# A change to a kernel

A Trainium2 kernel in Tile for eight cores. Each change is traced through the code before it is run; then its result is given, and at the end why.

## The inputs

From the reference program:

~~~python
D_MODEL = 1024
BATCH = 1
SEQ = 512
DEPTH = 2
CHUNK = 64
N_MIXERS = 3
Q_BLOCK = 128
EPS = 1e-6
ROPE_THETA = 10000.0
NEG = -1e30
H_A = 16
DH_A = 64
H_IDX = 8
D_IDX = 64
D_IDX_ROPE = 32
TOPK_MAX = 256
T5_BUCKETS = 32
T5_MAX_DIST = 128
A_IN = 3 * H_A * DH_A + H_IDX * D_IDX + D_IDX + H_IDX
H_B = 16
Q_LORA = 256
KV_LORA = 128
QK_NOPE = 64
QK_ROPE = 32
V_DIM = 64
B_DOWN = Q_LORA + KV_LORA + QK_ROPE
H_C = 16
DH_C = 64
LEFT_CHUNKS = 8
REL_MAX_PAST = 128
REL_SPAN = REL_MAX_PAST + CHUNK
D_FF = 2816
CONV_W = 3
N_A = (DEPTH + 2) // N_MIXERS
N_B = (DEPTH + 1) // N_MIXERS
N_C = DEPTH // N_MIXERS
kernel_name = 'hybrid_chunk_causal_dsa_mla_band_convffn'
_drawn_inputs = setup_float32
def setup_float32(seed: int = 0) -> dict:
    key = jax.random.key(0)
    ks = iter(jax.random.split(key, 32))
    f32 = jnp.float32
    def dense(shape, fan_in):
        return jax.random.normal(next(ks), shape, f32) * fan_in ** -0.5
    def gain(shape):
        return 1.0 + 0.05 * jax.random.normal(next(ks), shape, f32)
    def small(shape, s):
        return s * jax.random.normal(next(ks), shape, f32)
    return {
        'x': jax.random.normal(next(ks), (BATCH, SEQ, D_MODEL), f32),
        'norm_mix': gain((DEPTH, D_MODEL)),
        'norm_ffn': gain((DEPTH, D_MODEL)),
        't5_bias': small((T5_BUCKETS, H_A), 0.5),
        'a_w_in': dense((N_A, D_MODEL, A_IN), D_MODEL),
        'a_q_norm': gain((N_A, DH_A)),
        'a_k_norm': gain((N_A, DH_A)),
        'a_kidx_norm': gain((N_A, D_IDX)),
        'a_w_out': dense((N_A, H_A * DH_A, D_MODEL), H_A * DH_A),
        'b_w_down': dense((N_B, D_MODEL, B_DOWN), D_MODEL),
        'b_q_a_norm': gain((N_B, Q_LORA)),
        'b_kv_a_norm': gain((N_B, KV_LORA)),
        'b_w_uq': dense((N_B, Q_LORA, H_B * (QK_NOPE + QK_ROPE)), Q_LORA),
        'b_w_ukv': dense((N_B, KV_LORA, H_B * (QK_NOPE + V_DIM)), KV_LORA),
        'b_q_norm': gain((N_B, QK_NOPE + QK_ROPE)),
        'b_k_norm': gain((N_B, QK_NOPE + QK_ROPE)),
        'b_w_out': dense((N_B, H_B * V_DIM, D_MODEL), H_B * V_DIM),
        'c_w_in': dense((N_C, D_MODEL, 3 * H_C * DH_C), D_MODEL),
        'c_q_norm': gain((N_C, DH_C)),
        'c_k_norm': gain((N_C, DH_C)),
        'c_rel_bias': small((N_C, H_C, REL_SPAN), 0.5),
        'c_w_out': dense((N_C, H_C * DH_C, D_MODEL), H_C * DH_C),
        'f_w_up': dense((DEPTH, D_MODEL, 2 * D_FF), D_MODEL),
        'f_conv_w': dense((DEPTH, CONV_W, 2 * D_FF), CONV_W),
        'f_conv_b': small((DEPTH, 2 * D_FF), 0.01),
        'f_w_down': dense((DEPTH, D_FF, D_MODEL), D_FF),
    }
def setup_float32(seed=0):
    import zlib
    import numpy as np
    out = dict(_drawn_inputs(seed))
    spreads = {}
    factors = {'a_q_norm': 5.39,
     'a_k_norm': 5.29,
     'b_q_a_norm': 8.0,
     'b_kv_a_norm': 5.328,
     'b_q_norm': 8.0,
     'b_k_norm': 8.0,
     'f_conv_b': 5.37}
    for name, (base, spread) in spreads.items():
        noise = np.random.default_rng([zlib.crc32(name.encode()), seed]).standard_normal(out[name].shape)
        drawn = base * np.exp(spread * noise) if base else spread * noise
        out[name] = __import__('jax').numpy.asarray(drawn.astype(out[name].dtype))
    for name, factor in factors.items():
        out[name] = (out[name] * factor).astype(out[name].dtype)
    return out
def setup_inputs():
    return {k: jnp.asarray(v).astype(jnp.bfloat16) for k, v in setup_float32(0).items()}
~~~

## The kernel

This version passes the check below. Parts that the changes do not touch are left out, as marked.

~~~python
import numpy as np
import ml_dtypes
from concourse import bass, mybir
F32 = mybir.dt.float32
F16 = mybir.dt.float16
BF = mybir.dt.bfloat16
ALU = mybir.AluOpType
AF = mybir.ActivationFunctionType
AX = mybir.AxisListType
EPS = 1e-6
NEG = -1e30
G = [list(range(8))]
FFB = ((0, 128), (128, 128), (256, 96))
def input_shard_spec():
    return {
        "x": (None, ("core_a", "core_b"), None),
        "f_w_down": (None, ("core_a", "core_b", "hbm"), None),
    }
TAGS = {
    "f_up1": "f_up0", "f_dn1": "f_dn0", "f_cv1": "f_cv0", "pTb": "w_idx", "ya0": "w_idx", "ya1": "w_q", "ya2": "w_q2",
    "a_wo0": "w_k", "a_wo1": "w_v", "b_wo0": "w_k", "b_wo1": "w_v", "b_wd": "biasT", "x3": "x1",
    "h_all0_0": "w_q", "h_all0_1": "w_q2", "h_all1_0": "w_q", "h_all1_1": "w_q2", "act1": "act0",
    "rcv0": "k_all", "rcv1": "k_all",
    "part0_0": "qbd", "part0_1": "xt_f", "part1_0": "qbd", "part1_1": "xt_f",
    "rk_all": "xt_h", "sqn": "xt_l", "sqr": "xt_q", "qab": "xo_f", "qf": "xo_f", "qh": "xo_q", "oaT": "qro",
    "ckv_all": "ki_all", "kr_all": "xohl", "xh2": "xh1", "xh3": "xh1", "hT1_0": "hT0_0", "hT1_1": "hT0_1",
    "ukT": "acc", "qn": "S", "xT2": "W", "ckrow": "qiT", "oTb": "oT", "y0": "k_mine", "y1": "v_mine", "msk2": "oh", "sqk": "rl3",
}
def _rope_table():
    inv = 1.0 / (10000.0 ** (np.arange(0, 32, 2, dtype=np.float32) / np.float32(32)))
    ang = np.arange(512, dtype=np.float32)[:, None] * inv[None, :].astype(np.float32)
    c, s = np.cos(ang), np.sin(ang)
    return np.concatenate([c, c, -s, s], 1).astype(np.float32)
def _bucket_onehot():
    rel = np.arange(1024) - 511
    n = np.abs(rel)
    edges = np.array([8, 12, 16, 23, 32, 46, 64, 91])
    large = 7 + (n[:, None] >= edges[None, :]).sum(1)
    b = np.where(rel > 0, 16, 0) + np.where(n < 8, n, large)
    oh = np.zeros((32, 1024), np.float32)
    oh[b, np.arange(1024)] = 1
    return oh.astype(ml_dtypes.bfloat16)
def _rope_t():
    t = _rope_table()
    d = np.arange(128) % 32
    return np.stack([t[:, :32].T[d], t[:, 32:].T[d]], 1).astype(np.float32)
def _head(g, m):
    return 4 * (g // 2) + g % 2 + 2 * m
def _sel_k():
    s = np.zeros((128, 8, 48), np.float32)
    for q in range(128):
        for hp in range(8):
            s[q, hp, [2 * hp + q // 64, 32 + 2 * hp + q // 64]] = 1
    return s.reshape(128, 384)
def _sel_r():
    s = np.zeros((48, 8, 128), np.float16)
    for hp in range(8):
        for q in range(128):
            h = _head(hp, q // 64)
            s[[h, 32 + h], hp, q] = 1
    return s.reshape(48, 1024)
def kernel(tc, ins, outs):
# ... lines 63 to 81 left out
    with (
# ... lines 83 to 85 left out
        tc.tile_pool(name="dram", bufs=1, space=bass.MemoryType.DRAM) as dpool,
        tc.manual_schedule(engines={mybir.EngineType.SP}),
    ):
        dma = nc.sync.dma_start
        def PS(shape, dt=F32, name="ps"):
            return psum.tile(shape, dt, tag="ps", name=name)
        def warm(n, pin=None):
            for _ in range(n):
                m = nc.tensor.matmul(hot[:], wz[:, 0:128], wz[:], start=True, stop=True)
                if pin is not None:
                    behind(m, pin)
        def T(shape, dt, name):
            return sb.tile(shape, dt, name=name, tag=TAGS.get(name, name))
        def WK(shape, dt, tag, bufs=1, name=None):
            return wk.tile(shape, dt, tag=tag, bufs=bufs, name=name or tag)
        def after(a, b):
            tc.add_manual_dep(a.ins, b.ins.name, mybir.DependencyInfo(mybir.DependencyClass.Sync, mybir.DependencyReason.DATA), reason="order")
        def behind(a, b):
            tc.add_manual_dep(a.ins, b.ins.name, mybir.DependencyInfo(mybir.DependencyClass.NoSync, mybir.DependencyReason.DATA), reason="order")
        def gather(pairs, rep, sems=None):
            with tc.collective(replica_groups=G, shared_outs=[d for d, _ in pairs], sems=len(pairs)) as cc:
                ns = [cc.remote_dma_broadcast_einops(d, s, remote_sem=cc.sems[i], repeat=rep) for i, (d, s) in enumerate(pairs)]
                for i, (d, _) in enumerate(pairs):
                    cc.wait_inc(cc.sems[i], ns[i], acquire=[d])
        odd_a = nc.scalar.partition_id() % 2
# ... lines 111 to 114 left out
        dma(out=cey[:], in_=c_eye[:, :])
        a_w = ins["a_w_in"][0].rearrange("(p k) c -> p k c", k=8)
        w_idx = T([128, 8, 584], BF, "w_idx")
        g_mix = T([128, 8], BF, "g_mix")
        for k0, k1 in ((0, 3), (3, 6), (6, 8)):
            dma(out=w_idx[:, k0:k1, :], in_=a_w[:, k0:k1, 3072:3656])
            if k0 == 0:
                dma(out=g_mix[:], in_=ins["norm_mix"][0, :].rearrange("(p k) -> p k", k=8))
        x_t = T([128, 1024], BF, "x_t")
        dma(out=x_t[:], in_=ins["x"][0])
# ... lines 125 to 130 left out
        dma(out=kidx_g[:], in_=ins["a_kidx_norm"][0:1, :].broadcast_to([64, 64]))
        cbf = T([128, 9 * 128 + 4], BF, "cbf")
        dma(out=cbf[:], in_=c_bf[:, :])
        t5 = T([32, 16], BF, "t5")
        dma(out=t5[:], in_=ins["t5_bias"][:, :])
        oh = T([32, 576], BF, "oh")
        dma(out=oh[:], in_=c_oh[:, bass.ds(448 - pid * 64, 576)])
# ... lines 138 to 141 left out
        dma(out=w_k[:], in_=a_w[:, :, bass.ds(odd * 512 + 1024, 512)])
        grow = T([2, 128], BF, "grow")
        dma(out=grow[0:1, :].rearrange("o (a b) -> o a b", a=2), in_=ins["a_q_norm"][0:1, :].unsqueeze(1).broadcast_to([1, 2, 64]))
        dma(out=grow[1:2, :].rearrange("o (a b) -> o a b", a=2), in_=ins["a_k_norm"][0:1, :].unsqueeze(1).broadcast_to([1, 2, 64]))
# ... lines 146 to 150 left out
        dup_bf = cbf[:, 896:1152].rearrange("p (a b) -> p a b", a=2)
        cf16 = T([128, 128], F16, "cf16")
        nc.gpsimd.tensor_copy(cf16[:], cey[:])
        cf32 = T([128, 768], F32, "cf32")
        nc.gpsimd.tensor_copy(cf32[:, 0:384], cbf[:, 0:384])
        nc.gpsimd.tensor_copy(cf32[:, 384:768], cbf[:, 384:768])
        dup32, blk32, swp32 = cf32[:, 0:128], cf32[:, 128:256], cf32[:, 256:384]
        selk = cf32[:, 384:768].rearrange("p (a b) -> p a b", a=8)
        eye32 = cf32[:64, 0:64]
        wz = T([128, 512], BF, "wz")
        nc.gpsimd.memset(wz[:], 0.0)
        hot = psum.tile([128, 512], F32, tag="hot", bufs=1, name="hot")
        ones_bf = T([128, 128], BF, "ones_bf")
        nc.gpsimd.memset(ones_bf[:], 1.0)
        ones32 = T([64, 48], F32, "ones32")
        nc.gpsimd.memset(ones32[:], 1.0)
        epst = T([128, 1], F32, "epst")
        nc.gpsimd.memset(epst[:], EPS)
        qbd = T([128, 2, 8, 128], F16, "qbd")
        nc.gpsimd.memset(qbd[:], 0.0)
        qrb = T([128, 4, 2, 2, 64], F16, "qrb")
        nc.gpsimd.memset(qrb[:], 0.0)
        def rsqrt(o, i, scale=1.0, bias=None):
            nc.scalar.activation(o, i, AF.Ln, scale=scale, **({} if bias is None else {"bias": bias}))
            return nc.scalar.activation(o, o, AF.Exp, scale=-0.5)
        def bcast_mid(ap, n):
            return ap.unsqueeze(1).broadcast_to([ap.shape[0], n, ap.shape[1]])
        def bcast_in(ap, n):
            return ap.unsqueeze(2).broadcast_to([ap.shape[0], ap.shape[1], n])
        def split_hl(hi, lo, full, eng=None):
            nc.scalar.copy(hi, full)
            (eng or nc.vector).tensor_tensor(lo, full, hi, ALU.subtract)
        def mx_eps(sq, n, name):
            pm = PS([128, n], F32, "mx_ps")
            for k in range(8):
                nc.tensor.matmul(pm[:], ones_bf[:], sq[:, k, :], start=k == 0, stop=k == 7)
            m = T([1, n], F32, name)
            nc.scalar.activation(m[:], pm[0:1, :], AF.Copy, scale=EPS * 64 / 1024, bias=EPS * EPS * 64)
            hi, lo = T([1, n], BF, name + "_hi"), T([1, n], BF, name + "_lo")
            nc.gpsimd.tensor_copy(hi[:], m[:])
            nc.gpsimd.tensor_tensor(lo[:], m[:], hi[:], ALU.subtract)
            return hi, lo
        warm(6)
# ... lines 194 to 200 left out
        xoh, xol = xohl[:, :, 0, :], xohl[:, :, 1, :]
        for ks in (slice(0, 4), slice(4, 8)):
            nc.vector.tensor_tensor(xof[:, ks], pt[:, ks], bcast_in(g_mix[:, ks], 64), ALU.mult)
            nc.scalar.copy(xoh[:, ks], xof[:, ks])
            xol_i = nc.vector.tensor_tensor(xol[:, ks], xof[:, ks], xoh[:, ks], ALU.subtract)
        def row_ms(xs, n, d, name, pin=None):
            junk = WK([n, d], BF, "junk")
            ss = T([n, 1], F32, name)
            ms_i = nc.scalar.activation(junk[:], xs, AF.Square, accum_out=ss[:])
            if pin is not None:
                behind(ms_i, pin)
            nc.vector.tensor_scalar(ss[:], ss[:], 1.0 / d, EPS, ALU.mult, ALU.add)
            return ss
        ps_k = PS([64, 72], F32, "pski")
        ps_q = PS([128, 512], F32, "psqi")
        for k in range(8):
            for h, xx in enumerate((xoh, xol)):
                nc.tensor.matmul(ps_k[:], xx[:, k, :], w_idx[:, k, 512:584], start=k + h == 0, stop=k + h == 8)
        xtp = PS([128, 8, 128], BF, "xT_ps")
        xv = x_t[:].rearrange("r (q k) -> r k q", k=8)
# ... lines 221 to 223 left out
        xth, xtl = T([128, 8, 128], F16, "xt_h"), T([128, 8, 128], F16, "xt_l")
        for ks in (slice(0, 4), slice(4, 8)):
            nc.vector.tensor_tensor(xtf[:, ks], xtp[:, ks], bcast_in(g_mix[:, ks], 128), ALU.mult)
        for k in range(8):
            psq_i = nc.tensor.matmul(ps_q[:], xohl[:, k].rearrange("p a b -> p (a b)"), w_idx[:, k, 0:512], start=k == 0, stop=k == 7)
        mrow_o = row_ms(x_own[:], 64, 1024, "mrow_o")
        def rope_rows(dst, src, nh, tc_, ts_, eng=None):
            e = eng or nc.vector
            a = WK([src.shape[0], nh, 32], F32, f"rope_a{nh}")
            b = WK([src.shape[0], nh, 32], F32, f"rope_b{nh}")
            r1 = e.tensor_tensor(a[:], src, bcast_mid(tc_, nh), ALU.mult)
            sw = src.rearrange("p h (t d) -> p h t d", t=2)[:, :, ::-1, :]
            e.tensor_tensor(b[:].rearrange("p h (t d) -> p h t d", t=2), sw,
                            bcast_mid(ts_, nh).rearrange("p h (t d) -> p h t d", t=2), ALU.mult)
            e.tensor_tensor(dst, a[:], b[:], ALU.add)
            return r1
        rcos, rsin = rope[:64, 0:32], rope[:64, 32:64]
        kss = T([64, 1], F32, "kss")
        kj = WK([64, 64], F32, "kj")
        nc.scalar.activation(kj[:], ps_k[:, 0:64], AF.Square, accum_out=kss[:])
        meps = T([64, 1], F32, "meps")
# ... lines 245 to 247 left out
        wi = T([64, 8], F32, "wi")
        behind(nc.scalar.copy(wi[:], ps_k[:, 64:72]), krs_i)
        for ks in (slice(0, 4), slice(4, 8)):
            xth_i = nc.scalar.copy(xth[:, ks], xtf[:, ks])
            behind(xth_i, krs_i)
        ps_w = PS([128, 8], F32, "psw")
        nc.tensor.matmul(ps_w[:], dup32[:64, :], wi[:], start=True, stop=True)
        vec = T([16, 576], BF, "vec")
        for j, w in ((0, 512), (512, 64)):
            pv = PS([16, 512], F32, "pv")
            nc.tensor.matmul(pv[:, :w], t5[:], oh[:, j : j + w], start=True, stop=True)
            behind(nc.scalar.copy(vec[:, j : j + w], pv[:, :w]), xth_i)
        vecd = dpool.tile([16, 576], BF, name="vecd")
        dma(out=vecd[:], in_=vec[:])
# ... lines 262 to 265 left out
        rope_rows(kro[:, 32:64].unsqueeze(1), kin[:].unsqueeze(1), 1, rcos, rsin)
        khl = T([64, 2, 2, 64], F16, "khl")
        nc.vector.tensor_copy(khl[:, 0, :, :], bcast_mid(kro[:], 2))
        khl_i = nc.vector.tensor_tensor(khl[:, 1, :, :], bcast_mid(kro[:], 2), khl[:, 0, :, :], ALU.subtract)
        kip = PS([128, 2, 64], F16, "kip")
        for j in range(2):
            nc.tensor.transpose(kip[:, j, :], khl[:, j, :, :].rearrange("p a b -> p (a b)"), cf16[:64, :64])
        ki_mine = T([128, 2, 64], F16, "ki_mine")
        kic = nc.vector.tensor_copy(ki_mine[:], kip[:])
        w_q = [T([128, 4, 1024], BF, "w_q"), T([128, 4, 1024], BF, "w_q2")]
        wq_dma = [dma(out=w_q[i][:], in_=a_w[:, 4 * i : 4 * i + 4, 0:1024]) for i in range(2)]
        biasT = T([128, 8, 512], BF, "biasT")
        vd = vecd[:]
        for j in range(2):
            dma(out=biasT[64 * j : 64 * j + 64, :, :],
                  in_=bass.AP(vd.tensor, vd.offset + 576 * j, [[1, 64], [1152, 8], [1, 512]]))
        w_v = T([128, 8, 512], BF, "w_v")
        wv_dma = dma(out=w_v[:], in_=a_w[:, :, bass.ds(odd * 512 + 2048, 512)])
        after(wq_dma[0], kic)
        ki_all = T([128, 8, 2, 64], F16, "ki_all")
        qro = T([128, 8, 64], F32, "qro")
        psq3 = ps_q[:].rearrange("p (h d) -> p h d", h=8)
        behind(nc.scalar.copy(qro[:, :, 0:32], psq3[:, :, 0:32]), xth_i)
        wi2 = T([128, 4], F32, "wi2")
        pwv = ps_w[:].rearrange("p (a b) -> p a b", b=2)
        nc.scalar.copy(wi2[0:64, :], pwv[0:64, :, 0])
        nc.scalar.copy(wi2[64:128, :], pwv[64:128, :, 1])
        xoq = T([128, 8, 64], BF, "xo_q")
        nc.scalar.activation(xoq[:], pt[:], AF.Square)
        behind(rope_rows(qro[:, :, 32:64], psq3[:, :, 32:64], 8, rope[:, 0:32], rope[:, 32:64]), khl_i)
        qiT = T([128, 8, 64], F16, "qiT")
        for hs in (slice(0, 4), slice(4, 8)):
            qip = PS([128, 4, 64], F32, "qip")
            for h in range(hs.start, hs.stop):
                for j in range(2):
                    nc.tensor.matmul(qip[64 * j : 64 * j + 64, h - hs.start, :], qro[:, h, :], dup32[:, 0:64], start=True, stop=True)
            qih_i = nc.scalar.copy(qiT[:, hs], qip[:])
            qi_i = nc.vector.tensor_tensor(qiT[64:, hs], qip[64:], qiT[64:, hs], ALU.subtract)
        gather([(ki_all[:], ki_mine[:])], "R p a f -> S p R a f")
        for ks in (slice(0, 4), slice(4, 8)):
            nc.gpsimd.tensor_tensor(xtl[:, ks], xtf[:, ks], xth[:, ks], ALU.subtract)
        acc = T([128, 512], F32, "acc")
        for hp in range(4):
# ... lines 309 to 312 left out
            if hp == 0:
                nc.vector.tensor_scalar(acc[:], pss[:], 0.0, wi2[:, 0:1], ALU.max, ALU.mult)
            else:
                rl = WK([128, 512], F32, "cv1", 2, "rl")
                rl_i = nc.scalar.activation(rl[:], pss[:], AF.Relu)
                nc.vector.scalar_tensor_tensor(acc[:], rl[:], wi2[:, hp : hp + 1], acc[:], ALU.mult, ALU.add)
        pk = PS([128, 512], F32, "pk")
        for hp in range(2):
            n = 0
            for k in range(8):
                for xx in (xth, xtl):
                    nc.tensor.matmul(pk[:, hp * 128 : hp * 128 + 128], w_k[:, k, hp * 128 : hp * 128 + 128], xx[:, k, :],
                                     start=n == 0, stop=n == 15)
                    n += 1
# ... lines 327 to 329 left out
        S = T([128, 256], F32, "S")
        nc.vector.tensor_tensor(S[:], ps_s[:], msk[:], ALU.add)
        xtq = T([128, 8, 128], BF, "xt_q")
        behind(nc.scalar.activation(xtq[:], xtp[:], AF.Square), rl_i)
        pg = PS([128, 2], BF, "pg")
        nc.tensor.transpose(pg[:], grow[:], ident_bf[:2, :2])
        gqk = T([128, 2], F32, "gqk")
        behind(nc.scalar.copy(gqk[:], pg[:]), rl_i)
        def norm_T(praw, nh, n, mxe, gain, scale, dst, dt, ones, pieces=1):
            sq = WK([128, nh * n], dt, "lg", 3, "nsq")
            nc.scalar.activation(sq[:], praw[:], AF.Square)
            raw = WK([128, nh * n], F32, "cv0", 2, "nraw")
            nc.scalar.activation(raw[:], praw[:], AF.Copy, scale=gain)
            pss = PS([128, nh * n], F32, "nss")
            nc.tensor.matmul(pss[:], ones, sq[:], start=True, stop=False)
            for i, e in enumerate(mxe):
                nc.tensor.matmul(pss[:].rearrange("p (a b) -> p a b", a=nh), ones_bf[0:1, :], bcast_mid(e[:], nh), start=False, stop=i == 1)
            rs = WK([128, nh * n], F32, "sg", 2, "nrs")
            rsqrt(rs[:], pss[:], scale)
            w = nh * n // pieces
            for o in range(0, nh * n, w):
                nc.gpsimd.tensor_tensor(dst[:, o : o + w], raw[:, o : o + w], rs[:, o : o + w], ALU.mult)
                yield
        for hp in range(2, 4):
            n = 0
            for k in range(8):
                for xx in (xth, xtl):
                    nc.tensor.matmul(pk[:, hp * 128 : hp * 128 + 128], w_k[:, k, hp * 128 : hp * 128 + 128], xx[:, k, :],
                                     start=n == 0, stop=n == 15)
                    n += 1
        mxe_t = mx_eps(xtq, 128, "mxe_t")
        mxe_o = mx_eps(xoq, 64, "mxe_o")
        pq = PS([128, 512], F32, "pq")
        for hp in range(4):
            n = 0
            for k in range(8):
                for xx in (xoh, xol):
                    pq_i = nc.tensor.matmul(pq[:, hp * 64 : hp * 64 + 64], w_q[k // 4][:, k % 4, hp * 128 : hp * 128 + 128], xx[:, k, :],
                                     start=n == 0, stop=n == 15)
                    n += 1
        k_mine = T([128, 512], F16, "k_mine")
        next(norm_T(pk, 4, 128, mxe_t, gqk[:, 1:2], 1.0 / 64, k_mine[:], F32, blk32))
        k_all = T([128, 8, 512], F16, "k_all")
        gather([(k_all[:], k_mine[:])], "R p f -> S p R f")
        for hp in range(4, 8):
            n = 0
            for k in range(8):
                for xx in (xoh, xol):
                    pq_i = nc.tensor.matmul(pq[:, hp * 64 : hp * 64 + 64], w_q[k // 4][:, k % 4, hp * 128 : hp * 128 + 128], xx[:, k, :],
                                     start=n == 0, stop=n == 15)
                    n += 1
        qf = T([128, 8, 64], F32, "qf")
        qh, ql = T([128, 8, 64], F16, "qh"), T([128, 8, 64], F16, "ql")
        qn_ = norm_T(pq, 8, 64, mxe_o, gqk[:, 0:1], 1.0, qf[:].rearrange("p a b -> p (a b)"), BF, cbf[:, 128:256], 2)
        for hs in (slice(0, 4), slice(4, 8)):
            next(qn_)
            split_hl(qh[:, hs], ql[:, hs], qf[:, hs], nc.gpsimd)
            for i, t in enumerate((qh, ql)):
                for j in range(2):
                    ph = slice(64 * j, 64 * j + 64)
                    nc.scalar.copy(qbd[ph, i, hs, ph], t[ph, hs])
        rinv_t = T([128, 1], F32, "rinv_t")
        rsqrt(rinv_t[:], row_ms(x_t[:], 128, 1024, "mrow_t", rl_i)[:])
        pv = PS([128, 512], F32, "pvv")
        for k in range(8):
            pvv_i = nc.tensor.matmul(pv[:], xth[:, k, :], w_v[:, k, :], start=k == 0, stop=k == 7)
        v_mine = T([128, 512], F16, "v_mine")
        vc = nc.scalar.activation(v_mine[:], pv[:], AF.Copy, scale=rinv_t[:])
        v_all = T([128, 8, 512], F16, "v_all")
        gather([(v_all[:], v_mine[:])], "R p f -> S p R f")
        grow2 = T([32, 128], BF, "grow2")
        nc.gpsimd.memset(grow2[:], 0.0)
        dma(out=grow2[0:8, :], in_=ins["norm_mix"][1, :].rearrange("(k p) -> k p", p=128))
        dma(out=grow2[8:24, :], in_=ins["norm_ffn"][:, :].rearrange("l (k p) -> (l k) p", p=128))
        dma(out=grow2[24:26, :], in_=ins["b_q_a_norm"][0, :].rearrange("(k p) -> k p", p=128))
        dma(out=grow2[26:27, :], in_=ins["b_kv_a_norm"][0:1, :])
        dma(out=grow2[27:28, :].rearrange("o (a b) -> o a b", a=2), in_=ins["b_q_norm"][0:1, 0:64].unsqueeze(1).broadcast_to([1, 2, 64]))
        dma(out=grow2[28:29, :].rearrange("o (a b) -> o a b", a=2), in_=ins["b_k_norm"][0:1, 0:64].unsqueeze(1).broadcast_to([1, 2, 64]))
        dma(out=grow2[29:30, :].rearrange("o (a b) -> o a b", a=4), in_=ins["b_q_norm"][0:1, 64:96].unsqueeze(1).broadcast_to([1, 4, 32]))
        for j in range(2):
            dma(out=grow2[30:31, :].rearrange("o (a c b) -> o a c b", a=4, c=2)[:, :, j, :],
                in_=ins["b_q_norm"][0:1, 80 - 16 * j : 96 - 16 * j].unsqueeze(1).broadcast_to([1, 4, 16]))
        rope_g = T([64, 32], BF, "rope_g")
        dma(out=rope_g[:], in_=ins["b_k_norm"][0:1, 64:96].broadcast_to([64, 32]))
        rope_t = T([128, 2, 64], F32, "rope_t")
        dma(out=rope_t[:], in_=c_rt[:, :, bass.ds(pid * 64, 64)])
        mrow = T([128, 512], BF, "mrow")
        dma(out=mrow[:], in_=c_mrow[bass.ds(pid, 1), :].broadcast_to([128, 512]))
        selr = T([48, 8, 128], F16, "selr")
        dma(out=selr[:], in_=c_selr[:, :].rearrange("p (a b) -> p a b", a=8))
        def softmax_rows(mx, src, scale=None):
            P = WK([128, 512], F16, "P", 3)
            l = WK([128, 1], F32, "l", 3)
            nc.scalar.activation(P[:], src, AF.Exp, bias=mx, scale=1.0 if scale is None else scale, accum_out=l[:])
            rl_ = WK([128, 1], F32, "rlv", 3)
            nc.vector.reciprocal(rl_[:], l[:])
            nc.vector.tensor_scalar(P[:], P[:], rl_[:], None, ALU.mult)
            return P
        def transpose_P(P):
            pt = PS([128, 4, 128], F16, "ptp")
            for c in range(4):
                nc.tensor.transpose(pt[:, c, :], P[:, c * 128 : c * 128 + 128], cf16[:])
            return pt
        kv_ = k_all[:].rearrange("p (t g) (h r) -> p g h t r", g=2, h=4)
        oT = T([128, 8, 64], F16, "oT")
        pls, Ps, pTs = {}, {}, {}
        def a_qk(hp, stop=True):
            pl = pls[hp] = PS([128, 512], F32, "pl")
            plv = pl[:].rearrange("p (t r) -> p t r", t=4)
            kk = kv_[:, hp // 4, hp % 4]
            nc.tensor.matmul(pl[:], flip_bf, biasT[:, hp, :], start=True, stop=False)
            nc.tensor.matmul(plv, qbd[:, 0, hp, :], kk, start=False, stop=False)
            nc.tensor.matmul(plv, qbd[:, 1, hp, :], kk, start=False, stop=stop)
        def a_softmax(hp):
            pl = pls.pop(hp)
            mx = WK([128, 1], F32, "mx", 3)
            if hp == 0:
                lg = pl
                nc.vector.tensor_reduce(mx[:], pl[:], AX.X, ALU.max)
            else:
                lg = WK([128, 512], F32, "lg", 3)
                nc.vector.tensor_tensor_reduce(lg[:], pl[:], msk2[:], 1.0, -3e38, ALU.add, ALU.max, mx[:])
            nmx = WK([128, 1], F32, "nmx", 3)
            nc.vector.tensor_scalar(nmx[:], mx[:], -1.0, None, ALU.mult)
            Ps[hp] = softmax_rows(nmx[:], lg[:])
        def a_transpose(hp):
            pt = transpose_P(Ps.pop(hp))
            pT = pTs[hp] = WK([128, 4, 128], F16, "pT", 2)
            (nc.scalar.copy if hp % 2 else nc.vector.tensor_copy)(pT[:], pt[:])
        def a_pv(hp):
            pT = pTs.pop(hp)
            if hp % 2 == 0:
                pos.append(PS([128, 2, 64], F32, "po"))
            po = pos[-1]
            for j in range(2):
                ph = slice(64 * j, 64 * j + 64)
                for c in range(4):
                    o = (hp % 4) * 128 + 64 * j
                    nc.tensor.matmul(po[ph, hp % 2, :], v_all[:, 2 * c + hp // 4, o : o + 64], pT[:, c, ph], start=c == 0, stop=c == 3)
            if hp % 2:
                nc.scalar.copy(oT[:, hp - 1 : hp + 1, :], po[:])
        pos = []
        AHEAD = 2
        warm(8, pvv_i)
        a_qk(0, False)
        W = T([128, 256], F32, "W")
        srt = T([128, 128], F32, "srt")
        src = S
        for r in range(16):
            s8 = srt[:, 8 * r : 8 * r + 8]
            nc.vector.max(s8, src[:])
            if r < 15:
                nc.vector.match_replace(W[:], s8, src[:], -3e38)
            src = W
        ps_o = PS([128, 128], F32, "ps_o")
        nc.tensor.matmul(ps_o[:], swp32, srt[:], start=True, stop=True)
        mm = T([128, 127], F32, "mm")
        low = T([128, 1], F32, "low")
        nc.vector.tensor_scalar(low[:], srt[:, 127:128], -1e29, None, ALU.max)
        thr = T([128, 1], F32, "thr")
        nc.vector.tensor_tensor(mm[:], srt[:, 0:127], ps_o[:, 0:127][:, ::-1], ALU.min)
        nc.vector.tensor_reduce(thr[:], mm[:], AX.X, ALU.max)
        nc.vector.scalar_tensor_tensor(thr[:], thr[:], low[:], ps_o[:, 127:128], ALU.max, ALU.max)
        selm = T([128, 256], BF, "selm")
        nc.vector.tensor_scalar(selm[:], S[:], thr[:], NEG, ALU.is_lt, ALU.mult)
        def load_wo(src, tiles):
            wo = src.rearrange("(k p) c -> p k c", p=128)
            return [dma(out=t[:], in_=wo[:, 4 * i : 4 * i + 4, :]) for i, t in enumerate(tiles)]
        f_up, f_dn, f_cv = [], [], []
        def load_ffn(l):
            up = T([128, 8, 2, 352], BF, f"f_up{l}")
            wv = ins["f_w_up"][l].rearrange("(k p) c -> p k c", p=128)
            up_d = None
            cv = T([4, 2, 352], BF, f"f_cv{l}")
            for j in range(2):
                col = pid * 352 + 2816 * j
                d = dma(out=up[:, :, j, :], in_=wv[:, :, bass.ds(col, 352)])
                up_d = up_d or d
            w3 = lambda ap: ap.rearrange("r (j c) -> r j c", j=2)[:, :, bass.ds(pid * 352, 352)]
            dma(out=cv[0:3, :, :], in_=w3(ins["f_conv_w"][l]))
            dma(out=cv[3:4, :, :], in_=w3(ins["f_conv_b"][l : l + 1, :]))
            dn = T([128, 3, 1024], BF, f"f_dn{l}")
            dma(out=dn[:, 0:2, :], in_=ins["f_w_down"][l, 0:256, :].rearrange("(b p) c -> p b c", p=128))
            dma(out=dn[:96, 2, :], in_=ins["f_w_down"][l, 256:352, :])
            f_up.append(up)
            f_dn.append(dn)
            f_cv.append(cv)
            return up_d
        a_wo = [T([128, 4, 1024], BF, f"a_wo{i}") for i in range(2)]
        wo_dma = load_wo(ins["a_w_out"][0], a_wo)
        after(wo_dma[0], vc)
        load_ffn(0)
        uq = ins["b_w_uq"][0].rearrange("(k p) (h d) -> p k h d", p=128, h=16)
        b_ukv = T([128, 16, 128], BF, "b_ukv")
        dma(out=b_ukv[:], in_=ins["b_w_ukv"][0].rearrange("p (h d) -> p h d", h=16))
        b_ukn = T([128, 16, 64], BF, "b_ukn")
        dma(out=b_ukn[:], in_=ins["b_w_ukv"][0].rearrange("p (h d) -> p h d", h=16)[:, :, 0:64])
        b_uqn = T([128, 2, 16, 64], BF, "b_uqn")
        b_uqr = T([128, 2, 16, 32], BF, "b_uqr")
        for k in range(2):
            dma(out=b_uqn[:, k], in_=uq[:, k, :, 0:64])
            dma(out=b_uqr[:, k], in_=uq[:, k, :, 64:96])
        def out_proj(pm, oT, w, q, cs=(0, 1)):
            for c in cs:
                for hp in (2 * q, 2 * q + 1):
                    nc.tensor.matmul(pm[64 * c : 64 * c + 64, :], oT[:, hp, :], w[hp // 4][:, hp % 4, 512 * c : 512 * c + 512], start=hp == 0, stop=hp == 7)
        pmk = PS([128, 512], F32, "pmk")
        for t in (pls[0], pmk):
            for j in range(2):
                pmk_i = nc.tensor.matmul(t[:, 256 * j : 256 * j + 256], dup_bf[:, j, :], selm[:], start=t is pmk, stop=t is pmk or j == 1)
        msk2 = T([128, 512], BF, "msk2")
        nc.scalar.copy(msk2[:], pmk[:])
        a_qk(1)
        for hp in range(8 + 1):
            if hp < 8:
                a_softmax(hp)
            if hp + AHEAD < 8:
                a_qk(hp + AHEAD)
            if 0 <= hp - 1 < 8:
                a_transpose(hp - 1)
# ... lines 550 to 558 left out
        def ffn(l, pm, xres, x1, name, mid):
            xh = T([128, 512], F16, name)
            nc.vector.tensor_tensor(xh[:], pm[:], xres[:], ALU.add)
            junk = WK([128, 512], BF, "junk")
            ssc = T([128, 1], F32, f"ssc{l}")
            nc.scalar.activation(junk[:], xh[:], AF.Square, accum_out=ssc[:])
# ... lines 565 to 581 left out
            gather([(h_all[i][:], hT[i][:]) for i in range(2)], "R p k f -> S p R k f")
            behind(nc.vector.tensor_tensor(x1[:], pm[:], xres[:], ALU.add), hT_i)
            with tc.issue_after(hT_i.ins):
                mid()
                cvT = T([128, 3, 2, 4], F32, f"cvT{l}")
                pc = PS([128, 3, 2, 4], BF, "pc")
                for b, (o, w) in enumerate(FFB):
                    for j in range(2):
                        nc.tensor.transpose(pc[:w, b, j, :], f_cv[l][:, j, o : o + w], ident_bf[:4, :4])
                nc.scalar.copy(cvT[:, 0:2], pc[:, 0:2])
                nc.scalar.copy(cvT[:96, 2], pc[:96, 2])
            warm(5, dg_i)
            act = T([128, 3, 4, 8, 16], F16, f"act{l}")
            pus = {}
            up_i = None
            def up(b, j, half):
                nonlocal up_i
                o, w = FFB[b]
                if half == 0:
                    pus[b, j] = PS([128, 512], F32, "pu")
                for k in range(4):
                    up_i = nc.tensor.matmul(pus[b, j][:w, :].rearrange("p (r s) -> p r s", r=8), f_up[l][:, 4 * half + k, j, o : o + w],
                                     h_all[half][:, :, k, :], start=half + k == 0, stop=half == 1 and k == 3)
# ... lines 605 to 608 left out
            for j in range(2):
                for half in range(2):
                    up(2, j, half)
            for b, (o, w) in enumerate(FFB):
                cvd = []
                for j in range(2):
                    pu = pus[b, j]
                    cw = cvT[:w, b, j, :]
                    t = WK([128, 512], F32, f"cv{j}", 2)
                    nc.scalar.activation(t[:w, :], pu[:w, :], AF.Identity, bias=cw[:, 3:4], scale=cw[:, 2:3])
                    nc.vector.scalar_tensor_tensor(t[:w, 1:512], pu[:w, 0:511], cw[:, 1:2], t[:w, 1:512], ALU.mult, ALU.add)
                    nc.vector.scalar_tensor_tensor(t[:w, 2:512], pu[:w, 0:510], cw[:, 0:1], t[:w, 2:512], ALU.mult, ALU.add)
                    cvd.append(t)
                sg = WK([128, 512], F32, "sg", 2)
                silu_i = nc.scalar.activation(sg[:w, :], cvd[0][:w, :], AF.Silu)
                v4 = lambda ap: ap.rearrange("p (S t j) -> p S t j", S=8, t=4)
                (nc.vector if b == 2 else nc.gpsimd).tensor_tensor(
                    act[:w, b].rearrange("p t S j -> p S t j"), v4(sg[:w, :]), v4(cvd[1][:w, :]), ALU.mult)
            if l == 0:
# ... lines 628 to 632 left out
            for c in range(2):
                part = T([128, 4, 512], F16, f"part{l}_{c}")
                pds = [PS([128, 512], F32, "pd") for _ in range(4)]
                for b, (o, w) in enumerate(FFB):
                    for t in range(4):
                        pd_i = nc.tensor.matmul(pds[t][:], av[:w, b, t], f_dn[l][:w, b, 512 * c : 512 * c + 512], start=b == 0, stop=b == 2)
                for t in range(4):
                    (nc.scalar.copy if t % 2 else nc.vector.tensor_copy)(part[:, t, :], pds[t][:])
                parts.append(part)
            warm(8, pd_i)
# ... lines 643 to 660 left out
        dma(out=b_wd[:], in_=ins["b_w_down"][0].rearrange("(k p) c -> p k c", p=128))
        pg2 = PS([128, 32], BF, "pg2")
        nc.tensor.transpose(pg2[:], grow2[:], ident_bf[:32, :32])
        gT = T([128, 32], F32, "gT")
        nc.scalar.copy(gT[:], pg2[:])
        x1 = T([128, 512], F32, "x1")
        b_wo = [T([128, 4, 1024], BF, f"b_wo{i}") for i in range(2)]
# ... lines 668 to 670 left out
        def b_consts():
            gg = T([128, 1], F32, "gg")
            nc.vector.scalar_tensor_tensor(gg[:], gT[:, 27:28], 96.0 ** -0.5, gT[:, 28:29], ALU.mult, ALU.mult)
            for half in range(2):
                pu = PS([128, 4, 128], BF, "pukt")
                for q in range(4):
                    hp = half * 4 + q
                    nc.tensor.transpose(pu[:, q, :], b_ukn[:, 2 * hp : 2 * hp + 2, :].rearrange("p a b -> p (a b)"), ident_bf)
                nc.scalar.activation(ukT[:, half * 4 : half * 4 + 4, :], pu[:], AF.Copy, scale=gg[:])
            tb = T([64, 2, 32], F32, "tabk")
            nc.vector.tensor_tensor(tb[:, 0, :], rcos, rope_g[:], ALU.mult)
# ... lines 682 to 684 left out
            for i in range(2):
                nc.vector.tensor_scalar(rope_t[:, i, :], rope_t[:, i, :], gT[:, 29 + i : 30 + i], 96.0 ** -0.5, ALU.mult, ALU.mult)
                nc.vector.tensor_copy(b_uqs[:, :, :, 16 * i : 16 * i + 16], b_uqr[:, :, :, 16 - 16 * i : 32 - 16 * i])
        py, py_i = ffn(0, pm, x_of, x1, "xh1", b_consts)
        after(load_wo(ins["b_w_out"][0], b_wo)[0], py_i)
        xh = T([128, 512], F16, "xh2")
        nc.vector.tensor_tensor(xh[:], py[:], x1[:], ALU.add)
        junk = WK([128, 512], BF, "junk")
        ssc = T([128, 1], F32, "sscb")
        nc.scalar.activation(junk[:], xh[:], AF.Square, accum_out=ssc[:])
        x2 = T([128, 512], F32, "x2")
        x2_i = nc.scalar.copy(x2[:], py[:])
        pt = PS([128, 4, 2, 64], F16, "bT_ps")
        for k in range(4):
# ... lines 699 to 711 left out
        m = r3[:, 2:3]
        nc.vector.tensor_scalar(m, pss[:], 1.0 / 1024, EPS, ALU.mult, ALU.add)
        epm = T([64, 1], F32, "epm")
        nc.vector.tensor_scalar(epm[:], m, EPS, None, ALU.mult)
        for i, (a, d) in enumerate(((256, 128), (0, 256))):
            junk = WK([64, 256], BF, "junk")
            sc1 = T([64, 1], F32, f"sc1_{i}")
            nc.scalar.activation(junk[:, :d], pc[:, a : a + d], AF.Square, accum_out=sc1[:])
            nc.vector.scalar_tensor_tensor(r3[:, i : i + 1], sc1[:], 1.0 / d, epm[:], ALU.mult, ALU.add)
            if i == 0:
                rsqrt(r3[:, 0:1], r3[:, 0:1])
# ... lines 723 to 733 left out
        krs2 = T([64, 1], F32, "krs2")
        kj2 = WK([64, 32], F32, "kj2")
        nc.scalar.activation(kj2[:], krn[:], AF.Square, accum_out=krs2[:])
        krb = T([64, 48], F32, "krb")
        nc.scalar.activation(krb[:], ones32[:], AF.Copy, scale=krs2[:])
        pkn = PS([128, 8, 64], F32, "pkn")
        for hp in range(8):
            pkn_i = nc.tensor.matmul(pkn[:, hp, :], b_ukn[:, 2 * hp : 2 * hp + 2, :].rearrange("p a b -> p (a b)"), ck_mine[:], start=True, stop=True)
        sqk = T([128, 8, 64], F32, "sqk")
        nc.scalar.activation(sqk[:], pkn[:], AF.Square)
# ... lines 744 to 750 left out
        for hp in range(8):
            for k in range(2):
                nc.tensor.matmul(pqn[:, hp, :], b_uqn[:, k, 2 * hp : 2 * hp + 2, :].rearrange("p a b -> p (a b)"), cqT[:, k, :], start=k == 0, stop=k == 1)
        pqr = PS([128, 2, 4, 64], F32, "pqr")
        for v, w in enumerate((b_uqr, b_uqs)):
            for i in range(4):
                for k in range(2):
# ... lines 758 to 768 left out
        for hp in range(8):
# ... lines 770 to 816 left out
        pTb = T([128, 4, 8, 128], F16, "pTb")
# ... lines 818 to 820 left out
        def b_qk(hp):
            pl = pls[hp] = PS([128, 8, 64], F32, "plb")
            nc.tensor.matmul(pl[:], ident_bf, mrow[:], start=True, stop=False)
            nc.tensor.matmul(pl[:], qab[:, hp // 2, hp % 2].rearrange("p a b -> p (a b)"), ckv_all[:], start=False, stop=False)
            nc.tensor.matmul(pl[:], qrb[:, hp // 2, hp % 2].rearrange("p a b -> p (a b)"), kr_all[:], start=False, stop=True)
            pr = prs[hp] = PS([128, 512], F32, "pr")
            pr_i.append(nc.tensor.matmul(pr[:], selr[:, hp, :], rk_all[:].rearrange("p a b -> p (a b)"), start=True, stop=True))
        def b_softmax(hp):
            pl, pr = pls.pop(hp), prs.pop(hp)
            rks = WK([128, 512], F32, "cv0", 2, "rks")
            nc.scalar.copy(rks[:], pr[:])
            lg = WK([128, 512], F32, "lg", 3)
            mx = WK([128, 1], F32, "mxb", 2)
            nc.vector.tensor_tensor_reduce(lg[:], pl[:].rearrange("p a b -> p (a b)"), rks[:], 1.0, -3e38, ALU.mult, ALU.max, mx[:])
            mx2 = WK([128, 1], F32, "mxb2", 2)
            nc.vector.tensor_tensor(mx2[:], mx[:], nrq2[:, hp : hp + 1], ALU.mult)
            Ps[hp] = softmax_rows(mx2[:], lg[:], scale=rq2[:, hp : hp + 1])
        def b_transpose(hp):
            pt = transpose_P(Ps.pop(hp))
            nc.vector.tensor_copy(pTb[:, :, hp, :], pt[:])
        def b_pob(q):
            po = PS([128, 2, 128], F32, "pob")
            for t in range(4):
                nc.tensor.matmul(po[:], ckrow[:, t, :], pTb[:, t, 2 * q : 2 * q + 2, :], start=t == 0, stop=t == 3)
            nc.scalar.copy(oaT[:, 2 * q : 2 * q + 2].rearrange("p a m b -> p (a m b)"), po[:].rearrange("p a b -> p (a b)"))
        def b_pov(q):
            pov = PS([128, 2, 64], F32, "pov")
            for g, m in ((g, m) for g in (2 * q, 2 * q + 1) for m in range(2)):
                h = _head(g, m)
                ph = slice(64 * (h % 2), 64 * (h % 2) + 64)
                nc.tensor.matmul(pov[ph, h // 2 - 2 * q, :], b_ukv[:, h, 64:128], oaT[:, g, m, :], start=True, stop=True)
            nc.vector.tensor_copy(oTb[:, 2 * q : 2 * q + 2, :], pov[:])
        AHEAD = 2
        for hp in range(AHEAD):
            b_qk(hp)
        after(load_ffn(1), pr_i[0])
        for hp in range(8 + 1):
# ... lines 858 to 889 left out
~~~

## The check

Each version is built for the chip and then run in the instruction-level simulator with its race detector on. The run must end, and the outputs must be finite and agree with the reference within bounds. A version can fail by a data race, a semaphore race, a deadlock, NaN or inf, wrong values, a read of memory that it has not written, or a refusal by the build. The simulator fills memory that was never written with NaN and refuses most reads of bytes that still belong to an earlier tile. Tile gives a tile its slot at its first write; tiles of one tag take their slots in the order in which the code first writes them, while other ready work may be reordered; a deadlock over slots is found when the kernel is built.

## Change 1, to the kernel above

~~~diff
--- before.py
+++ after.py
@@ -17,7 +17,7 @@
         "f_w_down": (None, ("core_a", "core_b", "hbm"), None),
     }
 TAGS = {
-    "f_up1": "f_up0", "f_dn1": "f_dn0", "f_cv1": "f_cv0", "pTb": "w_idx", "ya0": "w_idx", "ya1": "w_q", "ya2": "w_q2",
+    "f_up1": "f_up0", "f_dn1": "f_dn0", "f_cv1": "f_cv0", "pTb": "w_idx", "uqs": "w_idx", "ya0": "w_idx", "ya1": "w_q", "ya2": "w_q2",
     "a_wo0": "w_k", "a_wo1": "w_v", "b_wo0": "w_k", "b_wo1": "w_v", "b_wd": "biasT", "x3": "x1",
     "h_all0_0": "w_q", "h_all0_1": "w_q2", "h_all1_0": "w_q", "h_all1_1": "w_q2", "act1": "act0",
     "rcv0": "k_all", "rcv1": "k_all",
@@ -281,6 +281,8 @@
                   in_=bass.AP(vd.tensor, vd.offset + 576 * j, [[1, 64], [1152, 8], [1, 512]]))
         w_v = T([128, 8, 512], BF, "w_v")
         wv_dma = dma(out=w_v[:], in_=a_w[:, :, bass.ds(odd * 512 + 2048, 512)])
+        uqs = T([128, 2, 16, 96], BF, "uqs")
+        dma(out=uqs[:], in_=ins["b_w_uq"][0].rearrange("(k p) (h d) -> p k h d", p=128, h=16))
         after(wq_dma[0], kic)
         ki_all = T([128, 8, 2, 64], F16, "ki_all")
         qro = T([128, 8, 64], F32, "qro")
@@ -348,8 +350,7 @@
             rsqrt(rs[:], pss[:], scale)
             w = nh * n // pieces
             for o in range(0, nh * n, w):
-                nc.gpsimd.tensor_tensor(dst[:, o : o + w], raw[:, o : o + w], rs[:, o : o + w], ALU.mult)
-                yield
+                yield nc.gpsimd.tensor_tensor(dst[:, o : o + w], raw[:, o : o + w], rs[:, o : o + w], ALU.mult)
         for hp in range(2, 4):
             n = 0
             for k in range(8):
@@ -368,7 +369,7 @@
                                      start=n == 0, stop=n == 15)
                     n += 1
         k_mine = T([128, 512], F16, "k_mine")
-        next(norm_T(pk, 4, 128, mxe_t, gqk[:, 1:2], 1.0 / 64, k_mine[:], F32, blk32))
+        k_i = next(norm_T(pk, 4, 128, mxe_t, gqk[:, 1:2], 1.0 / 64, k_mine[:], F32, blk32))
         k_all = T([128, 8, 512], F16, "k_all")
         gather([(k_all[:], k_mine[:])], "R p f -> S p R f")
         for hp in range(4, 8):
@@ -381,13 +382,7 @@
         qf = T([128, 8, 64], F32, "qf")
         qh, ql = T([128, 8, 64], F16, "qh"), T([128, 8, 64], F16, "ql")
         qn_ = norm_T(pq, 8, 64, mxe_o, gqk[:, 0:1], 1.0, qf[:].rearrange("p a b -> p (a b)"), BF, cbf[:, 128:256], 2)
-        for hs in (slice(0, 4), slice(4, 8)):
-            next(qn_)
-            split_hl(qh[:, hs], ql[:, hs], qf[:, hs], nc.gpsimd)
-            for i, t in enumerate((qh, ql)):
-                for j in range(2):
-                    ph = slice(64 * j, 64 * j + 64)
-                    nc.scalar.copy(qbd[ph, i, hs, ph], t[ph, hs])
+        next(qn_)
         rinv_t = T([128, 1], F32, "rinv_t")
         rsqrt(rinv_t[:], row_ms(x_t[:], 128, 1024, "mrow_t", rl_i)[:])
         pv = PS([128, 512], F32, "pvv")
@@ -395,6 +390,15 @@
             pvv_i = nc.tensor.matmul(pv[:], xth[:, k, :], w_v[:, k, :], start=k == 0, stop=k == 7)
         v_mine = T([128, 512], F16, "v_mine")
         vc = nc.scalar.activation(v_mine[:], pv[:], AF.Copy, scale=rinv_t[:])
+        for hs in (slice(0, 4), slice(4, 8)):
+            if hs.start:
+                next(qn_)
+            nc.scalar.copy(qh[:, hs], qf[:, hs])
+            ql_i = nc.gpsimd.tensor_tensor(ql[:, hs], qf[:, hs], qh[:, hs], ALU.subtract)
+            for i, t in enumerate((qh, ql)):
+                for j in range(2):
+                    ph = slice(64 * j, 64 * j + 64)
+                    nc.scalar.copy(qbd[ph, i, hs, ph], t[ph, hs])
         v_all = T([128, 8, 512], F16, "v_all")
         gather([(v_all[:], v_mine[:])], "R p f -> S p R f")
         grow2 = T([32, 128], BF, "grow2")
@@ -417,13 +421,17 @@
         dma(out=mrow[:], in_=c_mrow[bass.ds(pid, 1), :].broadcast_to([128, 512]))
         selr = T([48, 8, 128], F16, "selr")
         dma(out=selr[:], in_=c_selr[:, :].rearrange("p (a b) -> p a b", a=8))
-        def softmax_rows(mx, src, scale=None):
+        def softmax_rows(mx, src, scale=None, eng=None):
             P = WK([128, 512], F16, "P", 3)
             l = WK([128, 1], F32, "l", 3)
             nc.scalar.activation(P[:], src, AF.Exp, bias=mx, scale=1.0 if scale is None else scale, accum_out=l[:])
             rl_ = WK([128, 1], F32, "rlv", 3)
-            nc.vector.reciprocal(rl_[:], l[:])
-            nc.vector.tensor_scalar(P[:], P[:], rl_[:], None, ALU.mult)
+            if eng is nc.gpsimd:
+                eng.tensor_tensor(rl_[:], ones_bf[:, 0:1], l[:], ALU.divide)
+                eng.tensor_scalar(P[:], P[:], rl_[:], None, ALU.mult)
+            else:
+                nc.vector.reciprocal(rl_[:], l[:])
+                nc.vector.tensor_scalar(P[:], P[:], rl_[:], None, ALU.mult)
             return P
         def transpose_P(P):
             pt = PS([128, 4, 128], F16, "ptp")
@@ -442,16 +450,10 @@
             nc.tensor.matmul(plv, qbd[:, 1, hp, :], kk, start=False, stop=stop)
         def a_softmax(hp):
             pl = pls.pop(hp)
-            mx = WK([128, 1], F32, "mx", 3)
-            if hp == 0:
-                lg = pl
-                nc.vector.tensor_reduce(mx[:], pl[:], AX.X, ALU.max)
-            else:
-                lg = WK([128, 512], F32, "lg", 3)
-                nc.vector.tensor_tensor_reduce(lg[:], pl[:], msk2[:], 1.0, -3e38, ALU.add, ALU.max, mx[:])
+            lg = WK([128, 512], F32, "lg", 3)
             nmx = WK([128, 1], F32, "nmx", 3)
-            nc.vector.tensor_scalar(nmx[:], mx[:], -1.0, None, ALU.mult)
-            Ps[hp] = softmax_rows(nmx[:], lg[:])
+            nc.vector.tensor_tensor_reduce(lg[:], pl[:], msk2[:] if hp else wz[:], -1.0, 3e38, ALU.add, ALU.min, nmx[:])
+            Ps[hp] = softmax_rows(nmx[:], lg[:], scale=-1.0, eng=nc.gpsimd if 0 < hp < 7 else nc.vector)
         def a_transpose(hp):
             pt = transpose_P(Ps.pop(hp))
             pT = pTs[hp] = WK([128, 4, 128], F16, "pT", 2)
@@ -517,18 +519,18 @@
             return up_d
         a_wo = [T([128, 4, 1024], BF, f"a_wo{i}") for i in range(2)]
         wo_dma = load_wo(ins["a_w_out"][0], a_wo)
-        after(wo_dma[0], vc)
+        after(wo_dma[0], k_i)
+        after(wo_dma[1], ql_i)
         load_ffn(0)
-        uq = ins["b_w_uq"][0].rearrange("(k p) (h d) -> p k h d", p=128, h=16)
         b_ukv = T([128, 16, 128], BF, "b_ukv")
         dma(out=b_ukv[:], in_=ins["b_w_ukv"][0].rearrange("p (h d) -> p h d", h=16))
-        b_ukn = T([128, 16, 64], BF, "b_ukn")
-        dma(out=b_ukn[:], in_=ins["b_w_ukv"][0].rearrange("p (h d) -> p h d", h=16)[:, :, 0:64])
         b_uqn = T([128, 2, 16, 64], BF, "b_uqn")
         b_uqr = T([128, 2, 16, 32], BF, "b_uqr")
         for k in range(2):
-            dma(out=b_uqn[:, k], in_=uq[:, k, :, 0:64])
-            dma(out=b_uqr[:, k], in_=uq[:, k, :, 64:96])
+            nc.gpsimd.tensor_copy(b_uqn[:, k], uqs[:, k, :, 0:64])
+            nc.gpsimd.tensor_copy(b_uqr[:, k], uqs[:, k, :, 64:96])
+        b_ukn = T([128, 16, 64], BF, "b_ukn")
+        nc.gpsimd.tensor_copy(b_ukn[:], b_ukv[:, :, 0:64])
         def out_proj(pm, oT, w, q, cs=(0, 1)):
             for c in cs:
                 for hp in (2 * q, 2 * q + 1):
~~~

### Trace

1. The hunks, in order.
 - TAGS: `"uqs": "w_idx"` joins that tag (w_idx, uqs, ya0, pTb).
 - After `wv_dma`: new tile `uqs` [128,2,16,96] BF and one SP DMA into it.
 - `norm_T`: `yield` now hands back the gpsimd multiply.
 - `k_i = next(norm_T(pk, ...))` keeps that handle.
 - The q loop is cut. One `next(qn_)` stays. The split and the copies into `qbd` move below `vc`, with `ql_i` kept.
 - `softmax_rows` gains `eng`, with a gpsimd branch: `ALU.divide` into `rl_`, then `tensor_scalar` on `P`.
 - `a_softmax`: tag `mx` goes; one `tensor_tensor_reduce` with -1.0, 3e38, add, min writes `lg` and `nmx`; hp 0 reads `wz`.
 - Weights: two `after` edges replace one; `b_uqn`, `b_uqr` and `b_ukn` become gpsimd copies out of `uqs` and `b_ukv`; `uq` is gone.

2. Does `uqs` fit and get its slot? It takes 2*16*96*2 = 6144 bytes per partition; `w_idx` takes 8*584*2 = 9344, so the slot does not grow. The printed readers of `w_idx` are the `ps_k` and `ps_q` matmuls, all earlier in the code. They need `w_idx`, `xoh`, `xol` and `xohl`, none fed by a DMA behind `uqs`. The SP DMA therefore waits only on work that runs without it. `pTb` is first written far below the copies that read `uqs`. The write of `ya0` stands in a left-out line; its name and its sharing with `pTb` suggest a late place, but that cannot be confirmed.

3. SP order is manual, so could a wait in that queue stand in front of something it needs? The sequence is w_q, biasT, w_v, uqs, grow2 and the constants, then `wo_dma[0]`, `wo_dma[1]`, f_up0, f_cv0, f_dn0, b_ukv.
 - `wo_dma[0]` waits for `k_i` and for the `w_k` readers (`pk` matmuls). `k_i` needs pk, mxe_t and gqk, all fed by earlier loads.
 - `wo_dma[1]` waits for `ql_i` and the `w_v` readers (`pvv` matmuls). `ql_i` ends on the second trip and needs qf and qh, from `pq`, from w_q, which is loaded earlier.
 - b_ukv then feeds the gpsimd copy into `b_ukn`. If that copy stood before `ql_i` on gpsimd there would be a cycle: copy, b_ukv, wo_dma[1], `ql_i`. The code issues `ql_i` first, and the copy only becomes ready after a DMA that itself depends on `ql_i`, so no ready-order schedule puts it ahead. The cycle does not form.

4. The lost edge `after(wo_dma[0], vc)`: did it protect bytes? `a_wo0` lies over `w_k` and `a_wo1` over `w_v`. Their slots are released by the matmuls that read them, which Tile tracks. `vc` reads `pv` in PSUM, neither weight. The edge was pacing only.

5. The split generator. The first `next(qn_)` runs sq, raw, the nss matmuls and rsqrt, then multiplies columns 0:256 (w = 512/2 = 256). Then rinv_t, pv and `vc` are issued. Trip 1 of the new loop has `hs.start` = 0, skips `next`, and reads qf[:, 0:4], which are those 256 columns. Trip 2 has start 4, calls `next`, writes columns 256:512, then reads qf[:, 4:8]. Does anything take the slots of `raw` (cv0, 2 buffers) or `rs` (sg, 2 buffers) in between? `row_ms` takes `junk` and an `ss` tile; neither tag is touched. Their last accessor is the second multiply in any case. The eight copies to `qbd` have the same indices and precede `a_qk(0, False)` in the code.

6. `qh` shares `xo_q` with `xoq`, `qf` shares `xo_f`. The first writes keep their order, xoq then qh, and the `mx_eps` matmuls that read `xoq` are issued earlier. Nothing printed inserts another tile of these tags between.

7. The new reduce. Operands: `pl` in PSUM, `msk2` or `wz` in SBUF. The Trainium skill allows one PSUM tensor input on the Vector engine, and there is one. `wz` is [128,512] BF, the shape of `msk2`, memset to 0.0 early and never written again in the printed code. For hp 0 the mask is already in `pls[0]` through the `dup_bf` matmuls with `stop` at j = 1, so adding zero is right; for hp 1 to 7 `msk2` is added.

8. Signs. Taken as (in0 + in1) * scale, lg = -(logit + mask), and the min from 3e38 (below the fp32 maximum) gives nmx = -max. `softmax_rows` with scale -1.0 computes exp(-lg + nmx) = exp(logit + mask - max). A masked entry has lg near 1e30, so the exponent is about -1e30 and the result 0. The old calls all pass 1.0, so the printed code cannot show where the factor applies. Were it on in0 alone, the mask would come out with the wrong sign. The use of min and a matching exp scale fits the product reading; this stays a small doubt.

9. Is the gpsimd branch legal? It touches P, l, rl_ and ones_bf, all SBUF; GpSimd's ban on PSUM is not met. `ones_bf[:, 0:1]` is [128,1] and holds 1.0. 1/l in fp32 lands in F32 `rl_`, then P is scaled by it per partition. Each core reads only partitions it owns, so the Trainium skill's warning about consecutive Pool instructions across cores is not met: divide and scale stay on the same partitions. l comes from ACT, a tracked dependency. Whether divide is accepted there, with a BF and an F32 input, the Trainium skill does not say. `0 < hp < 7` sends hp 1 to 6 here; 0 and 7 take the vector branch, and `b_softmax` passes no `eng`, so it does too.

10. Ring depth: `lg` has 3 buffers. hp 0 now takes one, released after its exp; the exps do not need a later lg. P, l and rlv have 3 each; a_transpose(hp-1) frees P one step behind. No wait closes on itself.

11. Copies. `uqs[p,k,h,d]` uses the same rearrange as the old `uq`, so 0:64 and 64:96 are the old slices for k = 0 and 1. `b_ukv[:, :, 0:64]` equals the old b_ukn load. Each source is fully DMA-written before, and consumers of b_uqn, b_uqr and b_ukn come later under unchanged names. `uq` appears in no other printed line; `mx` as a tag was used only here.

12. Weighing. No certain fault is found. The remaining doubts are the divide on GpSimd, a refusal by the build, and the place of the -1.0 factor, wrong values. The riskiest new access is `uqs` in the `w_idx` slot, closed by the earlier `ps_q` matmuls with `w_idx[:, k, 0:512]` as its last printed readers. The forecast is that the version passes.

Verdict before the run: it passes the check (chance of passing: 82 in 100).

### Result

The version was refused by the build.

~~~text
AssertionError: tensor_tensor on nc.gpsimd: divide with in0 dt.bfloat16, in1 dt.float32 and out dt.float32 has no Pool-engine datapath: with a floating-point out the Pool engine runs only pow, or add, subtract and mult on floating-point inputs (neuron-cc: NCC_IBIR766 "the Pool engine only supports pow/add/subtract/mult for float TensorTensor", or NCC_IXCG966 / NCC_IXCG083 when in0 is a 32- or 64-bit integer); use nc.vector.tensor_tensor
~~~

## Trying a fix

The build refuses `eng.tensor_tensor(rl_[:], ones_bf[:, 0:1], l[:], ALU.divide)`, a line that the change added to `softmax_rows`. The message's in0 dt.bfloat16 is `ones_bf`, its in1 dt.float32 is `l`, and its float32 out is `rl_`. With a floating-point out a `tensor_tensor` on the Pool engine runs only pow, or add, subtract and mult on floating-point inputs, so casting the ones would not help. `a_softmax` passes `nc.gpsimd` for hp 1 to 6, so hp 1 meets the line first. Steps 9 and 12 left the acceptance of divide open. A repair must supply 1/l in `rl_` from a supported operation. `nc.vector.reciprocal`, already used for hp 0 and 7, does so with no constant tile of exponents. The wide multiply of `P` can stay on GpSimd. No other printed line divides there.

~~~diff
--- before.py
+++ after.py
@@ -428,5 +428,5 @@
             rl_ = WK([128, 1], F32, "rlv", 3)
             if eng is nc.gpsimd:
-                eng.tensor_tensor(rl_[:], ones_bf[:, 0:1], l[:], ALU.divide)
+                nc.vector.reciprocal(rl_[:], l[:])
                 eng.tensor_scalar(P[:], P[:], rl_[:], None, ALU.mult)
             else:
~~~

No divide reaches GpSimd any more, and the six Pool multiplies by `rl_` use mult on SBUF operands. Each now waits for a Vector reciprocal, an edge that Tile tracks; `l`, `P` and `rlv` keep 3 buffers, and no tile is added. The refusal may have hidden a second fault: the place of the -1.0 factor in the reduce, or the form of the Pool `tensor_scalar`. Both look sound, so a pass is likely. Chance of passing: 83 in 100.

The patched version passed the check.

The run confirms that a Vector reciprocal cures the refusal and that the Pool `tensor_scalar` multiply of `P` builds with agreeing values; the patched version was not run on a chip. The patch gives up one part of the change: for hp 1 to 6 the reciprocal goes back to the Vector engine, so each Pool multiply waits for it. No other hunk was tested alone.

## Why change 1 failed

The rule that decides the case comes from the build's message: it turns on the operation as well as the dtypes, and division is outside the set that the Pool engine runs when the output is floating-point. Before the change `softmax_rows` had no `eng` argument. Every head took its reciprocal and its scaling of `P` on the Vector engine, so no divide was ever asked of GpSimd.

On a chip. The build refuses this version, so no program exists and nothing reaches a chip.

The trace in hindsight. Step 9 fell short. It checked reach, partitions and memory for the new branch and left the divide itself open as a doubt; step 12 carried that doubt and still forecast a pass. The printed code gave a warning: the other printed `tensor_tensor` calls on gpsimd use `ALU.mult` or `ALU.subtract`, and the line replaced is `nc.vector.reciprocal`. That pattern does not prove the refusal, but divide has no precedent among those calls.

Step 8's doubt about the place of the -1.0 factor falls: the patched version keeps the `tensor_tensor_reduce` line and its values agree. Step 4's reading of the lost `vc` edge and step 10's count of the `lg` buffers hold.

To carry over. When an elementwise step moves from the vector engine to gpsimd, check that the ALU operation itself exists there for the dtypes of the output and the inputs: with a floating-point out the message allows `tensor_tensor` only pow, or add, subtract and mult on floating-point inputs.
